# A change to a kernel

A Trainium2 kernel in Tile. Each change is traced through the code before it is run; then its result is given, and at the end why.

## The inputs

From the reference program:

~~~python
D_MODEL = 1024
BATCH = 1
SEQ = 512
DEPTH = 1
MEM_LEN = 256
EPS = 1e-6
S5_WIDTH = 512
S5_GROUP = 16
S5_GROUPS = S5_WIDTH // S5_GROUP
S5_STATE = 64
SGU_WIDTH = 1024
SGU_HEADS = 8
SGU_HEAD_DIM = SGU_WIDTH // SGU_HEADS
CHUNK = 128
XATTN_HEADS = 4
XATTN_HEAD_DIM = D_MODEL // XATTN_HEADS
D_FF = ((8 * D_MODEL // 3 + 255) // 256) * 256
OFF_U = S5_WIDTH
OFF_V = OFF_U + SGU_WIDTH
OFF_GA = OFF_V + SGU_WIDTH
OFF_GB = OFF_GA + D_MODEL
IN_COLS = OFF_GB + D_MODEL
DEPTH_2 = 2
HEAD_DIM = 64
BLOCK = 128
ROPE_THETA = 10000.0
FOX_HEADS = 8
DSA_HEADS = 8
IDX_HEADS = 4
IDX_DIM = 64
DSA_TOPK_MAX = 256
RET_HEADS = 8
SWA_Q_HEADS = 8
SWA_KV_HEADS = 2
SWA_WINDOW = 128
N_BRANCH = 4
BRANCH_WIDTH = 8 * HEAD_DIM
D_FF_2 = 2816
CONV_WIDTH = 3
N_IN = sum(COL_SIZES)
_drawn_inputs = setup_inputs
def setup_inputs(seed=0):
    out = dict(first_inputs(seed))
    for name, value in second_inputs(seed + 1).items():
        if name != "x":
            out[name + "_2"] = value
    return out
def setup_inputs(seed=0):
    import zlib
    import numpy as np
    out = dict(_drawn_inputs(seed))
    spreads = {}
    factors = {'s5_lam_re': 64.0,
     'sgu_ln_g': 6.073,
     'sgu_ln_b': 6.312,
     'sgu_bias': 3.577,
     'xattn_norm_g': 8.0,
     'mem_norm_g': 6.455,
     'forget_bias_2': 31.544,
     'ret_norm_2': 5.306,
     'attn_sinks_2': 59.47,
     'conv_b_2': 4.88,
     'final_norm_2': 7.737,
     'ffn_norm_g': 6.608,
     'ffn_norm_2': 3.678}
    for name, (base, spread) in spreads.items():
        noise = np.random.default_rng([zlib.crc32(name.encode()), seed]).standard_normal(out[name].shape)
        drawn = base * np.exp(spread * noise) if base else spread * noise
        out[name] = __import__('jax').numpy.asarray(drawn.astype(out[name].dtype))
    for name, factor in factors.items():
        out[name] = (out[name] * factor).astype(out[name].dtype)
    return out
~~~

## The kernel

This version passes the check below. Parts that the changes do not touch are left out, as marked.

~~~python
import math
from contextlib import ExitStack
import numpy as np
import concourse.bass as bass
import concourse.tile as tile
from concourse import mybir
F32 = mybir.dt.float32
F32R = mybir.dt.float32r
AF = mybir.ActivationFunctionType
ALU = mybir.AluOpType
AX = mybir.AxisListType
PSUM = bass.MemoryType.PSUM
DRAM = bass.MemoryType.DRAM
P = 128
S = 512
D = 1024
KT = D // P
MEM = 256
EPS = 1e-6
NEG = -1e30
NFF = 22
FF_GROUPS = (6, 6, 5, 5)
NL = 2
CHUNKS = 4
MAGIC = 12582912.0
LEAD, RATE = (8, 3, 3, 3), 2
NSLOT = 52
NSLOT2 = 12
NTMP = 10
LO_MIX1, LO_MEM, LO_MIX2, LO_FFN = 1000, 2, 1000, 0
INV_FREQ = (
    1.0, 0.7498942017555237, 0.5623413324356079, 0.4216965138912201,
    0.3162277638912201, 0.23713736236095428, 0.17782793939113617, 0.1333521455526352,
    0.10000000149011612, 0.07498941570520401, 0.05623412877321243, 0.04216964915394783,
    0.03162277862429619, 0.0237137358635664, 0.017782794311642647, 0.01333521492779255,
    0.009999999776482582, 0.007498942315578461, 0.005623413249850273, 0.0042169648222625256,
    0.003162277862429619, 0.0023713738191872835, 0.0017782794311642647, 0.0013335214462131262,
    0.0010000000474974513, 0.0007498941849917173, 0.000562341301701963, 0.00042169648804701865,
    0.0003162277862429619, 0.0002371373848291114, 0.00017782794020604342, 0.0001333521504420787,
)
VEC = {}
_n = 0
# ... lines 43 to 51 left out
NVEC = _n
CST = {}
_n = 0
for _name, _w in (
    ("ident", 128), ("ones", 128), ("maskc", 512), ("maskw", 256), ("gC", 4),
    ("zeta", 8), ("sel4", 8), ("cos", 512), ("sin", 512), ("tri", 512), ("dmT", 1024), ("xi", 512),
):
    CST[_name] = (_n, _n + _w)
    _n += _w
NCST = _n
class Builder:
    def __init__(self, ctx, tc, I, O, start, stop, dbg):
        self.ctx, self.tc, self.nc = ctx, tc, tc.nc
        self.I, self.O = I, O
        self.start, self.stop, self.dbg = start, stop, dbg
        self.n = 0
        self.bg, self.bg2 = [], []
        self.lo_every, self.n_lo = 0, 0
        pool = lambda name, bufs, **k: ctx.enter_context(tc.tile_pool(name=name, bufs=bufs, **k))
        self.cst = pool("cst", 1)
        self.wp = pool("wp", 3)
        self.gp = pool("gp", 1)
        self.ps = pool("ps", 1, space=PSUM)
        self.dram = pool("dram", 1, space=DRAM)
    def nm(self, s):
        self.n += 1
        return f"{s}_{self.n}"
    def t(self, pool, shape, tag, dt=F32, bufs=None):
        kw = {} if bufs is None else {"bufs": bufs}
        return pool.tile(list(shape), dt, name=self.nm(tag), tag=tag, **kw)
    def g(self, dt=F32, n=None):
        x = self.gp.tile([P, S], dt, name=self.nm("g"), tag="g", bufs=NSLOT)
        return x if n is None else x[:, :n]
    def g2(self, dt=F32):
        return self.ap.tile([P, S], dt, name=self.nm("h"), tag="h", bufs=NSLOT2)
    def tmp(self, dt=F32):
        return self.gp.tile([P, S], dt, name=self.nm("tmp"), tag="tmp", bufs=NTMP)
    def bank(self, tag):
        bufs = {"mm": 4, "sc": 3, "pv": 1}[tag]
        return self.ps.tile([P, 512], F32, name=self.nm("ps" + tag), tag=tag, bufs=bufs)
    def tt(self, out, a, b, op, eng=None):
        (eng or self.nc.vector).tensor_tensor(out, a, b, op)
    def mul(self, out, a, b, eng=None):
        self.tt(out, a, b, ALU.mult, eng)
    def add(self, out, a, b, eng=None):
        self.tt(out, a, b, ALU.add, eng)
    def sub(self, out, a, b, eng=None):
        self.tt(out, a, b, ALU.subtract, eng)
    def act(self, out, in_, func, **k):
        self.nc.scalar.activation(out, in_, func, **k)
    def vec(self, name, i=None):
        a, b = VEC[name]
        return self.vt[:, a:b] if i is None else self.vt[:, a + i:a + i + 1]
    def cs(self, name):
        a, b = CST[name]
        return self.ct[:, a - self.ct0:b - self.ct0]
    def cload(self, name, i=0, long=False):
        x = self.g() if long else self.tmp()
        a = CST[name][0] + i * S
        self.nc.sync.dma_start(x, self.I["cst"][:, a:a + S])
        return x
    def pump(self, n=1):
        for q in (self.bg2, self.bg):
            for _ in range(n if q is self.bg else 1):
                while q:
                    try:
                        next(q[0])
                        break
                    except StopIteration:
                        q.pop(0)
    def drain(self, *gens):
        for g in gens:
            for q in (self.bg, self.bg2):
                if g in q:
                    q.remove(g)
            for _ in g:
                pass
    def debug(self, name, ap):
        if name in self.dbg:
            self.nc.sync.dma_start(self.O[name], ap)
    def split(self, hi, lo, src, scale=None, eng=None):
        nc = self.nc
        if scale is None:
            nc.scalar.copy(hi, src)
            self.sub(lo, src, hi.bitcast(F32), eng)
        else:
            self.act(hi, src, AF.Copy, scale=scale)
            nc.vector.scalar_tensor_tensor(lo, src, scale, hi.bitcast(F32), ALU.mult, ALU.subtract)
    def raw(self, src, width):
        raw = self.t(self.wp, [P, 1024], "raw", bufs=2)
        self.nc.sync.dma_start(raw[:, :width], src)
        return raw
    def weights(self, src, width, raw=None):
        raw = raw or self.raw(src, width)
        hi = self.t(self.wp, [P, 1024], "hi", F32R)
        lo = self.t(self.wp, [P, 1024], "lo", F32R)
        self.n_lo += 1
        pool = self.lo_every and self.n_lo % self.lo_every != 0
        self.split(hi[:, :width], lo[:, :width], raw[:, :width], eng=self.nc.gpsimd if pool else None)
        return hi, lo
    def mm3(self, out, sh, sl, mh, ml, start, stop):
        mm = self.nc.tensor.matmul
        mm(out, sh, mh, start=start, stop=False)
        mm(out, sh, ml, start=False, stop=False)
        mm(out, sl, mh, start=False, stop=stop)
    def gemm_b(self, ps, w, x, start=True, stop=True, off=0):
        hi, lo = w
        for k, (xh, xl) in enumerate(x):
            a = off + k * P
            self.mm3(ps, hi[:, a:a + P], lo[:, a:a + P], xh, xl,
                     start and k == 0, stop and k == len(x) - 1)
    def gemm_a(self, src, x, ncol, units, ntok=S):
        nt = ntok // P
        banks = [self.bank("mm") for _ in range(nt)]
        per = len(x) // units
        for u in range(units):
            hi, lo = self.weights(src[u], per * ncol)
            for c in range(nt):
                for k in range(per):
                    xh, xl = x[u * per + k]
                    sl = slice(c * P, (c + 1) * P)
                    self.mm3(banks[c][:, :ncol], xh[:, sl], xl[:, sl],
                             hi[:, k * ncol:(k + 1) * ncol], lo[:, k * ncol:(k + 1) * ncol],
                             u == 0 and k == 0, u == units - 1 and k == per - 1)
        return banks
    def rms_prep(self, xs, gname, n, gain=None):
        out = []
        acc = self.tmp()[:, :n]
        for k, x in enumerate(xs):
            if n <= S // 2:
                both = self.g(F32R)
                xh, xl = both[:, :n], both[:, n:2 * n]
            else:
                xh, xl = self.g(F32R), self.g(F32R)
            self.split(xh, xl, x, scale=self.vec(gname, k))
# ... lines 187 to 189 left out
    def square_sum(self, acc, x, k, g=None):
        kw = {} if g is None else {"scale": g}
        if k == 0:
            self.act(acc, x, AF.Square, **kw)
        else:
            sq = self.tmp()[:, :acc.shape[1]]
            self.act(sq, x, AF.Square, **kw)
            self.add(acc, acc, sq, self.nc.gpsimd if k < KT - 2 else None)
    def column_sums(self, acc, n):
        bk = self.bank("sc")
        for c in range(n // P):
            self.nc.tensor.matmul(bk[:, c:c + 1], acc[:, c * P:(c + 1) * P], self.ones[:, 0:1],
                                  start=True, stop=True)
        return bk[:, :n // P]
    def rstd_of(self, acc, n):
        rc = self.t(self.gp, [P, n // P], f"rc{n}", bufs=2)
        self.act(rc, self.column_sums(acc, n), AF.Sqrt, scale=1.0 / D, bias=self.eps)
        self.nc.vector.reciprocal(rc, rc)
        return self.to_row(rc, n), rc
    def to_row(self, rc, n):
        dg = self.tmp()[:, :n]
        for c in range(n // P):
            self.nc.vector.tensor_scalar(dg[:, c * P:(c + 1) * P], self.ident, rc[:, c:c + 1], None,
                                         ALU.mult)
        bk = self.bank("sc")
        self.nc.tensor.matmul(bk[:, :n], self.ones, dg, start=True, stop=True)
        rb = self.g(F32, n)
        self.nc.scalar.copy(rb, bk[:, :n])
        return rb
    def run(self):
        nc, I = self.nc, self.I
# ... lines 221 to 227 left out
        self.xd = self.dram.tile([KT, P, S], F32, name="xd")
        if self.start == "all":
            with ExitStack() as st:
                self.mp = st.enter_context(self.tc.tile_pool(name="mp", bufs=1))
# ... lines 232 to 237 left out
            self.ffn1()
            if self.stop == "ffn1":
                return
            self.final1()
            if self.stop == "block1":
                return
        else:
            self.x = [self.g() for d in range(KT)]
            for d in range(KT):
                nc.sync.dma_start(self.x[d], I["xin"][d])
        self.block2()
    def mix1(self):
        nc, I = self.nc, self.I
        self.rate, self.lo_every = 1, LO_MIX1
        xa_d = self.dram.tile([S, 512], F32, name="xa_d")
        banks = [self.bank("mm") for _ in range(CHUNKS)]
        x, xs = [], [self.g() for _ in range(KT)]
        raws = [None] * 4
        for k in range(KT):
            nc.sync.dma_start(xs[k], I["xT"][k])
            if k in (1, 3):
                raws[k // 2] = self.raw(I["w_xa"][k // 2], 1024)
        self.lo_every = 0
        for u in range(4):
            for k in (2 * u, 2 * u + 1):
                xh, xl = self.g(F32R), self.g(F32R)
                self.split(xh, xl, xs[k], scale=self.vec("g_mix", k))
                x.append((xh, xl))
            hi, lo = self.weights(I["w_xa"][u], 1024, raws[u])
            if u == 3:
                acc = self.tmp()
# ... lines 269 to 271 left out
            for c in range(CHUNKS):
                for k in range(2):
                    xh, xl = x[2 * u + k]
                    sl = slice(c * P, (c + 1) * P)
                    ws = slice(k * 512, (k + 1) * 512)
                    self.mm3(banks[c], xh[:, sl], xl[:, sl], hi[:, ws], lo[:, ws],
                             u == 0 and k == 0, u == 3 and k == 1)
        self.lo_every = LO_MIX1
        for c in range(CHUNKS):
            o = self.tmp()
            self.act(o, banks[c], AF.Copy, scale=self.rc[:, c:c + 1])
            nc.sync.dma_start(xa_d[c * P:(c + 1) * P], o)
        s5 = self.s5(xa_d)
        self.bg.append(s5)
        self.pump(10)
        zv = [[self.g() for _ in range(2)] for _ in range(CHUNKS)]
        for hf in range(2):
            banks = self.gemm_a(I["w_zv"][hf], x, 512, 4)
            for c in range(CHUNKS):
                self.act(zv[c][hf], banks[c], AF.Gelu_apprx_tanh, scale=self.rc[:, c:c + 1])
            self.pump(6)
        for c in range(CHUNKS):
            st = self.t(self.mp, [P, 2, 6], "bnst", bufs=2)
# ... lines 295 to 305 left out
        for hf in range(2):
            nc.sync.dma_start(ws[hf], I["sgu_w"][:, hf * 512:(hf + 1) * 512])
            nc.sync.dma_start(bs[hf], I["sgu_bias"][hf * 512:(hf + 1) * 512].partition_broadcast(P))
        yb = []
        for h in range(8):
            ps = self.bank("mm")
# ... lines 312 to 315 left out
            w = ws[h // 4][:, h % 4 * P:h % 4 * P + P]
            pb = self.bank("sc")
            nc.tensor.matmul(pb[:, :P], self.ones, w, start=True, stop=True)
            bias = self.t(self.mp, [P, P], "sgub", bufs=2)
            nc.vector.scalar_tensor_tensor(bias, pb[:, :P], self.vec("ln_b", h),
                                           bs[h // 4][:, h % 4 * P:h % 4 * P + P], ALU.mult, ALU.add)
            pm = self.bank("pv")
            for c in range(CHUNKS):
                nc.tensor.matmul(pm[:, c * P:(c + 1) * P], zv[c][h // 4][:, h % 4 * P:h % 4 * P + P], w,
# ... lines 325 to 333 left out
            self.split(yh, yl, y)
            yb.append((yh, yl))
            self.pump(4)
        self.merged = [self.g() for _ in range(KT)]
        for d in range(KT):
            t = self.gate1(I["w_gb"][d], x, self.tmp())
            self.pump(4)
            ps = self.bank("mm")
            self.gemm_b(ps, self.weights(I["w_proj_b"][d], KT * P), yb)
            nc.vector.scalar_tensor_tensor(self.merged[d], t, 1.0, ps, ALU.add, ALU.mult)
            self.pump(4)
        self.drain(s5)
        s5 = self.s5_out()
        self.bg.append(s5)
        ga = []
        for d in range(KT):
            ga.append(self.gate1(I["w_ga"][d], x, self.g()))
            self.pump(2)
            if d == 2:
                m, fin = self.memory_norm()
# ... lines 354 to 357 left out
        self.vx = [[self.g() for _ in range(2)] for _ in range(2)]
        self.drain(s5)
        self.memory_v(m, rm[1], 0)
        ys = self.ys5h
# ... lines 362 to 388 left out
    def gate1(self, src, x, g):
        ps = self.bank("mm")
        self.gemm_b(ps, self.weights(src, KT * P), x)
        self.mul(g, ps, self.rb)
        self.act(g, g, AF.Tanh, scale=0.5)
        return g
    def memory_norm(self):
        ms = []
        for d in range(0, KT, 2):
            both = self.tmp()
            ms += [both[:, :MEM], both[:, MEM:]]
            for k in (d, d + 1):
                self.nc.sync.dma_start(ms[k], self.I["memT"][k])
        return self.rms_prep(ms, "g_mem", MEM)
    def memory_k(self, m, rb):
        I = self.I
        self.kx = [self.g() for _ in range(4)]
        for n in range(KT):
            ps = self.bank("mm")[:, :MEM]
            self.gemm_b(ps, self.weights(I["w_k"][n], KT * P), m)
            with self.tc.high_priority():
                self.mul(self.kx[n // 2][:, n % 2 * MEM:(n % 2 + 1) * MEM], ps, rb)
            self.pump(1)
    def memory_v(self, m, rc, hf):
        banks = self.gemm_a(self.I["w_v"][hf], m, 512, 4, MEM)
        for t in range(2):
            self.act(self.vx[t][hf], banks[t], AF.Copy, scale=rc[:, t:t + 1])
    def cmul(self, outr, outi, ar, ai, br, bi, shape, eng=None, neg_im=False):
        n = math.prod(shape)
        pat = " ".join(f"a{i}" for i in range(len(shape)))
# ... lines 419 to 432 left out
    def s5(self, xa_d):
        nc, I, mp = self.nc, self.I, self.mp
        V, G = nc.vector, nc.gpsimd
        mm = nc.tensor.matmul
# ... lines 437 to 444 left out
        PR, PI = self.t(mp, [P, 9, 32], "s5pr"), self.t(mp, [P, 9, 32], "s5pi")
# ... lines 446 to 481 left out
        PW = [self.t(mp, [P, 8, 32], f"s5pw{z}") for z in range(2)]
        PC = [self.t(mp, [P, 8, 32], f"s5pc{z}") for z in range(2)]
# ... lines 484 to 494 left out
        U = []
        xav = xa_d.rearrange("(j s) f -> j s f", s=8)
        for hf in range(2):
            X0 = self.t(mp, [64, 8, 256], "b8", bufs=2)
            nc.sync.dma_start(X0, xav[:, :, hf * 256:(hf + 1) * 256])
            X = self.t(mp, [64, 16, P], "b8", bufs=2)
# ... lines 501 to 509 left out
        H = self.t(mp, [P, 64, 2, 32], "s5h")
        sgc = [P, G4, 8, 16]
        v4 = lambda a: a.rearrange("p (g s c) -> p g s c", g=G4, s=8)
        def wide(tab, e):
            return tab[:, :, e * G4:(e + 1) * G4].rearrange("p s g -> p g s")[:, :, :, None].to_broadcast(sgc)
        def narrow(tab, e):
            return r3(tab)[:, e * G4:(e + 1) * G4][:, :, None, :].to_broadcast(sgc)
        for e in range(8):
            W = [self.tmp(), self.tmp()]
            self.cmul(v4(W[0]), v4(W[1]), wide(PW[0], e), wide(PW[1], e), narrow(Br, e), narrow(Bi, e),
                      (G4, 8, 16))
            WT = []
# ... lines 522 to 550 left out
    def s5_out(self):
        nc, I, mp = self.nc, self.I, self.mp
        V, G = nc.vector, nc.gpsimd
        mm = nc.tensor.matmul
# ... lines 555 to 560 left out
        for q in range(4):
            if q % 2 == 0:
                h1 = self.t(mp, [48, 16, P], "b8", bufs=2)
                h0 = self.t(mp, [48, 16, 16], "s5h0")
                CX = []
                for e4 in range(4):
                    e = q * 2 + e4
                    CC = [self.g(), self.g()]
# ... lines 569 to 571 left out
                    BB = []
# ... lines 573 to 598 left out
                zd = self.dram.tile([16, 16, 15, 16], F32, name=f"zd{q}")
# ... lines 600 to 609 left out
            for hf in range(2):
# ... lines 611 to 618 left out
                for g in range(G4):
                    out = zb[hf * 64:(hf + 1) * 64, g * P:(g + 1) * P]
                    u = U[q][:, (hf * G4 + g) * 64:(hf * G4 + g + 1) * 64]
                    CC = CX[e % 4]
# ... lines 623 to 651 left out
        nc, I = self.nc, self.I
# ... lines 653 to 669 left out
    def xhead(self, h, q, o):
        nc = self.nc
        mm = nc.tensor.matmul
        pts = []
        for cp in range(2):
# ... lines 675 to 684 left out
            for c2 in range(2):
                sl = slice(c2 * MEM, (c2 + 1) * MEM)
                self.act(pt[:, sl], ps[:, sl], AF.Exp, scale=0.0625, bias=st[:, c2:c2 + 1],
                         accum_out=st[:, 2 + c2:3 + c2])
            nc.vector.reciprocal(st[:, 2:4], st[:, 2:4])
            for c2 in range(2):
                sl = slice(c2 * MEM, (c2 + 1) * MEM)
                nc.vector.tensor_scalar(pt[:, sl], pt[:, sl], st[:, 2 + c2:3 + c2], None, ALU.mult)
            pts.append(pt)
        yield
        yield
        ptT = []
        for pt in pts:
            tr = self.bank("sc")
            for m in range(2):
                for c2 in range(2):
                    a = c2 * MEM + m * P
                    nc.tensor.transpose(tr[:, (m * 2 + c2) * P:(m * 2 + c2 + 1) * P], pt[:, a:a + P],
                                        self.ident)
            ptT.append(self.tmp())
            nc.scalar.copy(ptT[-1], tr)
        yield
        for i in range(2):
            pv = self.bank("pv")
            for cp in range(2):
                for m in range(2):
                    mm(pv[:, cp * 256:(cp + 1) * 256],
                       self.vx[m][h // 2][:, h % 2 * 256 + i * P:h % 2 * 256 + (i + 1) * P],
                       ptT[cp][:, m * 256:(m + 1) * 256], start=m == 0, stop=m == 1)
            yh, yl = self.g(F32R), self.g(F32R)
            self.split(yh, yl, pv)
            o[2 * h + i] = (yh, yl)
        yield
    def ffn1(self):
        nc, I = self.nc, self.I
# ... lines 720 to 759 left out
        self.act(r1, self.column_sums(a1, S), AF.Sqrt, scale=1.0 / D, bias=self.eps)
# ... lines 761 to 774 left out
    def block2(self):
        nc, tc = self.nc, self.tc
        ap = self.ctx.enter_context(tc.tile_pool(name="ap", bufs=1))
        self.ap = ap
        a, b = CST["maskc"][0], CST["sel4"][1]
        self.ct0 = a
        self.ct = self.t(ap, [P, b - a], "cst2")
        nc.sync.dma_start(self.ct, self.I["cst"][:, a:b])
        for l in range(NL):
# ... lines 784 to 790 left out
    def finish(self):
        nc = self.nc
        acc = self.tmp()
        for k in range(KT):
            self.square_sum(acc, self.x[k], k)
            self.act(self.x[k], self.x[k], AF.Copy, scale=self.vec("g_fin2", k))
        rb, _ = self.rstd_of(acc, S)
        for k in range(KT):
            self.mul(self.x[k], self.x[k], rb, nc.gpsimd if k % 3 == 2 else None)
            nc.sync.dma_start(self.O["out"][k], self.x[k])
    def project(self, src, x):
        bk = self.bank("mm")
        self.gemm_b(bk, self.weights(src, KT * P), x)
        return bk
    def rope(self, bk, o):
        nc = self.nc
        xs = self.tmp()
        for k in range(4):
            nc.scalar.copy(xs[k * 32:k * 32 + 32], bk[(k ^ 1) * 32:(k ^ 1) * 32 + 32])
        self.mul(o, bk, self.cosR)
        self.mul(xs, xs, self.sinR, nc.gpsimd)
        self.add(o, o, xs)
        return o
    def stack_q(self, o):
        q = [self.g(F32R) for _ in range(2)]
        for i in range(2):
            r, z = slice(i * 64, i * 64 + 64), slice(64 - i * 64, 128 - i * 64)
            self.nc.scalar.copy(q[i][r], o[r])
            self.sub(q[i][z], o[r], q[i][r].bitcast(F32))
        return q
    def stack_k(self, o):
        hh, ll = [self.g(F32R) for _ in range(2)], [self.g(F32R) for _ in range(2)]
        for i in range(2):
            r, z = slice(i * 64, i * 64 + 64), slice(64 - i * 64, 128 - i * 64)
            self.nc.scalar.copy(hh[i][r], o[r])
            self.nc.scalar.copy(hh[i][z], o[r])
            for w in (r, z):
                self.sub(ll[i][w], o[r], hh[i][r].bitcast(F32))
        return hh, ll
    def attend(self, ys, pair, score, mask, init, value, blocks, sinks=None):
        nc = self.nc
        pv = None
        pend = None
        for c in list(range(CHUNKS)) + [None]:
            nxt = None
            if c is not None:
                bl = blocks(c)
                nk = len(bl) * P
                pt = [self.t(self.ap, [P, S], "prob", bufs=5) for _ in range(2)]
                nmx = self.t(self.ap, [P, 2], "nmx", bufs=4)
                sm = self.t(self.ap, [P, 2], "sm", bufs=4)
                for i in range(2):
                    ps = self.bank("sc")
                    score(i, c, ps[:, :nk], bl[0] * P, nk)
                    nc.vector.tensor_tensor_reduce(
                        pt[i][:, :nk], ps[:, :nk], mask(c), -0.125, init(i), ALU.add, ALU.min,
                        nmx[:, i:i + 1])
                yield
                for i in range(2):
                    self.act(pt[i][:, :nk], pt[i][:, :nk], AF.Exp, scale=-1.0,
                             bias=nmx[:, i:i + 1], accum_out=sm[:, i:i + 1])
                if sinks is not None:
                    es = self.t(self.ap, [P, 2], "es", bufs=4)
                    self.add(es, sinks(pair), nmx)
                    self.act(es, es, AF.Exp)
                    self.add(sm, sm, es)
                nc.vector.reciprocal(sm, sm)
                for i in range(2):
                    nc.vector.tensor_scalar(pt[i][:, :nk], pt[i][:, :nk], sm[:, i:i + 1], None,
                                            ALU.mult)
                nxt = (c, bl, pt)
                yield
            if pend is not None:
                pc, bl, pt = pend
                if pv is None:
                    pv = self.bank("pv")
                n = len(bl)
                tt = []
                for i in range(2):
                    tr = self.bank("sc")
                    for j in range(n):
                        nc.tensor.transpose(tr[:, j * P:(j + 1) * P], pt[i][:, j * P:(j + 1) * P],
                                            self.ident)
                    ptT = self.t(self.ap, [P, S], "probT", bufs=3)
                    nc.scalar.copy(ptT[:, :n * P], tr[:, :n * P])
                    tt.append(ptT)
                yield
                for j, b in enumerate(bl):
                    for i in range(2):
                        nc.tensor.matmul(pv[i * 64:(i + 1) * 64, pc * P:(pc + 1) * P],
                                         value(i, b), tt[i][:, j * P:(j + 1) * P],
                                         start=j == 0, stop=j == n - 1)
                yield
            pend = nxt
        yh, yl = self.g(F32R), self.g(F32R)
        self.split(yh, yl, pv)
        ys[pair] = (yh, yl)
        yield
    def fox_bias(self, l, msc):
        nc, ap = self.nc, self.ap
        n4 = [P, CHUNKS, 8]
        f = self.t(ap, n4, "ff")
        a = self.t(ap, n4, "fa")
        self.add(f, msc[:, :, 196:204], self.vec(f"fb{l}")[:, None, :].to_broadcast(n4))
        self.nc.vector.scalar_tensor_tensor(a, f, -1.0, f, ALU.mult, ALU.min)
        self.act(a, a, AF.Exp)
        self.act(a, a, AF.Ln, bias=1.0)
        nc.vector.tensor_scalar(f, f, 0.0, None, ALU.min)
        self.sub(f, f, a)
        tri, sel = self.cload("tri"), self.cs("sel4")
        self.fq, self.fk = [], []
        for hg in range(2):
            fe = self.tmp()
            nc.gpsimd.memset(fe, 0.0)
            fe = fe.rearrange("p (c i r) -> p c i r", c=CHUNKS, i=4)
            nc.gpsimd.tensor_copy(fe[:, :, :, 0:4],
                                  f[:, :, hg * 4:hg * 4 + 4, None].to_broadcast([P, CHUNKS, 4, 4]))
            bk = self.bank("sc")
            for c in range(CHUNKS):
                nc.tensor.matmul(bk[:, c * P:S], fe[:, c].rearrange("p i r -> p (i r)"),
                                 tri[:, :S - c * P], start=c == 0, stop=c == CHUNKS - 1)
            f8, fh, fl = self.tmp(), self.tmp(F32R), self.tmp()
            nc.vector.tensor_scalar(f8, bk, 8.0, None, ALU.mult)
            nc.scalar.copy(fh, f8)
            self.sub(fl, f8, fh.bitcast(F32))
            for z, lst in ((0, self.fq), (4, self.fk)):
                r, u = self.g(F32R), self.tmp()
                nc.vector.tensor_scalar(u, fl, sel[:, z + 1:z + 2], sel[:, z + 2:z + 3], ALU.mult, ALU.add)
                nc.vector.scalar_tensor_tensor(r, fh.bitcast(F32), sel[:, z:z + 1], u, ALU.mult, ALU.add)
                lst.append(r)
    def maskc(self, c):
        return self.cs("maskc")[:, S - (c + 1) * P:S]
    def fox_pair(self, ys, pair, pq, pk, va):
        nc, ap = self.nc, self.ap
        tq, tk = self.tmp(), self.tmp()
        self.mul(tk, pk, self.rb)
# ... lines 927 to 935 left out
        def score(i, c, ps, k0, nk):
            r = slice(i * 64, i * 64 + 64)
            h = 2 * pair + i
            qs = slice(c * P, (c + 1) * P)
            mm = nc.tensor.matmul
            mm(ps, q[i][:, qs], kk[i][:, k0:k0 + nk], start=True, stop=False)
            mm(ps, q[i][r, qs], kl[r, k0:k0 + nk], start=False, stop=False)
            r = slice(h % 4 * 32, h % 4 * 32 + 4)
            mm(ps, self.fq[h // 4][r, qs], self.fk[h // 4][r, k0:k0 + nk], start=False, stop=True)
        return self.attend(ys, pair, score, self.maskc, lambda i: 3e38,
                           lambda i, b: va[b][:, pair * P + i * 64:pair * P + i * 64 + 64],
                           lambda c: list(range(c + 1)))
    def rope_pair(self, ys, pair, q, hh, ll, mask, init, value, blocks, sinks=None):
        nc = self.nc
        def score(i, c, ps, k0, nk):
            qs = slice(c * P, (c + 1) * P)
            r = slice(i * 64, i * 64 + 64)
            nc.tensor.matmul(ps, q[i][:, qs], hh[:, k0:k0 + nk], start=True, stop=False)
            nc.tensor.matmul(ps, q[i][r, qs], ll[r, k0:k0 + nk], start=False, stop=True)
        return self.attend(ys, pair, score, mask, init, value, blocks, sinks)
    def select(self, si, hh, ll, msc):
        nc, ap = self.nc, self.ap
        wi = self.t(ap, [P, CHUNKS, 4], "wi")
        nc.vector.tensor_scalar(wi, msc[:, :, 192:196], 0.0625, None, ALU.mult)
        self.masks = {}
        for c in range(1, CHUNKS):
            nk = (c + 1) * P
            sc = self.g(F32, nk)
            for h in range(4):
                ps = self.bank("sc")
                r = slice(h % 2 * 64, h % 2 * 64 + 64)
                nc.tensor.matmul(ps[:, :nk], si[h][:, c * P:(c + 1) * P], hh[:, :nk],
                                 start=True, stop=False)
                nc.tensor.matmul(ps[:, :nk], si[h][r, c * P:(c + 1) * P], ll[r, :nk],
                                 start=False, stop=True)
                w = wi[:, c, h:h + 1]
                if h == 0:
                    nc.vector.tensor_scalar(sc, ps[:, :nk], 0.0, w, ALU.max, ALU.mult)
                else:
                    r = self.tmp()
                    self.act(r[:, :nk], ps[:, :nk], AF.Relu)
                    nc.vector.scalar_tensor_tensor(sc, r[:, :nk], w, sc, ALU.mult, ALU.add)
            self.add(sc[:, c * P:nk], sc[:, c * P:nk], self.cs("maskc")[:, 384:512])
            self.masks[c] = sc
            yield
        m8 = self.t(ap, [P, 8], "m8", bufs=3)
        for r in range(16):
            for c in range(1, CHUNKS):
                sc = self.masks[c]
                m8 = self.t(ap, [P, 8], "m8", bufs=3)
                nc.vector.max(m8, sc)
                nc.vector.match_replace(sc, m8, sc, -3.0e38)
            yield
        for c in range(1, CHUNKS):
            sc = self.masks[c]
            nc.vector.tensor_scalar(sc, sc, -1e37, NEG, ALU.is_gt, ALU.mult)
        yield
    def retain(self, ys, q, k, vc, sg):
        nc, ap = self.nc, self.ap
        mm = nc.tensor.matmul
        v3 = [P, 8, 64]
        dmT = [self.cload("dmT", g, True).rearrange("p (h n) -> p h n", h=4) for g in range(2)]
        xi = self.cload("xi", 0, True).rearrange("p (j n) -> p j n", j=4)
        gC = self.cs("gC")[:, :, None].to_broadcast([P, 4, P])
        zeta = self.cs("zeta")[:, :, None].to_broadcast(v3)
        R = None
        y8 = []
        mv = self.t(ap, [P, CHUNKS, 8, 2], "rmv")
        for c in range(CHUNKS):
            cs = slice(c * P, (c + 1) * P)
            at = []
            for g in range(2):
                ps = self.bank("sc")
                r = slice(g * 64, g * 64 + 64)
                for j in range(4):
# ... lines 1011 to 1013 left out
                at.append(a)
            yield
            py = self.bank("pv")
            if c:
                qx = self.tmp().rearrange("p (h n) -> p h n", h=4)
                for j in range(4):
                    self.mul(qx[:, j], q[j][:, cs], xi[:, j], nc.gpsimd)
            for j in range(4):
                if c:
                    mm(py[:, j * P:(j + 1) * P], qx[:, j], R[:, j], start=True, stop=False,
                       skip_group_check=True)
                for i in range(2):
                    h = 2 * j + i
                    mm(py[:, h * 64:(h + 1) * 64], at[i][:, j], vc[c][:, h * 64:h * 64 + 64],
                       start=not c, stop=True, skip_group_check=True)
            yield
            if c < CHUNKS - 1:
                tr = self.bank("sc")
                for j in range(4):
                    nc.tensor.transpose(tr[:, j * P:(j + 1) * P], k[j][:, cs], self.ident)
                kz = self.tmp().rearrange("p (h d) -> p h d", h=8)
                self.mul(kz, tr.rearrange("p (h d) -> p h d", h=8), zeta)
                yield
                kz = kz.rearrange("p h d -> p (h d)")
                pr = self.bank("sc")
                for j in range(4):
                    mm(pr[:, j * P:(j + 1) * P], kz[:, j * P:(j + 1) * P],
# ... lines 1041 to 1043 left out
                if c == 0:
                    nc.gpsimd.memset(Rn, 0.0)
                    for i in range(2):
                        r = slice(i * 64, i * 64 + 64)
                        nc.vector.tensor_copy(Rn[r, :, r], pr[r, :, r])
                else:
                    self.mul(Rn, R, gC, nc.gpsimd)
                    for i in range(2):
                        r = slice(i * 64, i * 64 + 64)
                        self.add(Rn[r, :, r], Rn[r, :, r], pr[r, :, r])
                R = Rn
                yield
            y = self.tmp().rearrange("p (h d) -> p h d", h=8)
            nc.scalar.copy(y, py.rearrange("p (h d) -> p h d", h=8))
            y8.append(y)
            yield
            for h in range(8):
                st = self.t(ap, [P, 6], "rst", bufs=8)
                nc.vector.bn_stats(st, y[:, h])
                nc.vector.bn_aggr(mv[:, c, h], st)
            yield
        rs = self.t(ap, [P, CHUNKS, 8], "rrs")
        self.act(rs, mv[:, :, :, 1], AF.Sqrt, bias=self.eps)
        nc.vector.reciprocal(rs, rs)
        yield
        for c, y in enumerate(y8):
            cs = slice(c * P, (c + 1) * P)
# ... lines 1071 to 1074 left out
            self.mul(y2, y2, sg[c])
            yield
            tr = self.bank("sc")
            for j in range(4):
                nc.tensor.transpose(tr[:, j * P:(j + 1) * P], y2[:, j * P:(j + 1) * P], self.ident)
# ... lines 1080 to 1082 left out
            for j in range(4):
                self.split(ys[j][0][:, cs], ys[j][1][:, cs], tr[:, j * P:(j + 1) * P])
            yield
    def natural(self, src, x, out, ncol, units=4, scale=True):
        banks = self.gemm_a(src, x, ncol, units)
        self.pump(self.rate)
        for c in range(CHUNKS):
            self.act(out[c][:, :ncol], banks[c][:, :ncol], AF.Copy, scale=self.rc[:, c:c + 1])
    def branch(self, l, n, y, x, first, gens=(), lead=3):
        nc = self.nc
        gs = []
        def gate(d):
            bk = self.bank("mm")
            self.gemm_b(bk, self.weights(self.I["w_gates"][l, n, d], KT * P), x)
            g = self.merged[d] if first else self.tmp()
            self.mul(g, bk, self.rb)
            self.act(g, g, AF.Tanh, scale=0.5)
            gs.append(g)
            self.pump(self.rate)
        for d in range(lead):
            gate(d)
        self.drain(*gens)
        wb = None
        for d in range(KT):
            if d + lead < KT:
                gate(d + lead)
            if d % 2 == 0:
                wb = self.weights(self.I["w_branch"][l, n, d // 2], 1024)
            bb = self.bank("mm")
            self.gemm_b(bb, wb, [y[j] for j in range(4)], off=(d % 2) * 512)
            g = gs[d]
            nc.vector.scalar_tensor_tensor(g, g, 1.0, bb, ALU.add, ALU.mult)
            if not first:
                self.add(self.merged[d], self.merged[d], g, nc.gpsimd)
            self.pump(self.rate)
    def out_proj(self, src, xd, m=None, scale=0.5, late=0):
        nc = self.nc
        if m is None:
            m = []
            for d in range(KT):
                xh, xl = self.g(F32R), self.g(F32R)
                self.split(xh, xl, self.merged[d])
                m.append((xh, xl))
        self.x = [None] * KT
        early = []
        if late:
            n = KT - late
            for d in range(2):
                ps, w = self.bank("mm"), self.weights(src[d], KT * P)
                self.gemm_b(ps, w, m[:n], stop=False)
                early.append((ps, w))
                self.pump(2)
            self.drain(*list(self.bg))
        for d in range(KT):
            if d < len(early):
                ps, w = early[d]
                self.gemm_b(ps, w, m[n:], start=False, off=n * P)
            else:
                ps = self.bank("mm")
                self.gemm_b(ps, self.weights(src[d], KT * P), m)
            xr = self.g()
            nc.sync.dma_start(xr, xd[d])
            nc.vector.scalar_tensor_tensor(xr, ps, scale, xr, ALU.mult, ALU.add)
            self.x[d] = xr
    def mix2(self, l):
        nc, ap, I = self.nc, self.ap, self.I
        self.rate, self.lo_every = 1, LO_MIX2
        wr = I["w_rope"][l]
        if self.x is None:
            x, fin = self.normed
        else:
            x, fin = self.rms_prep(self.x, f"g_attn{l}", S)
            for d in range(KT):
                nc.sync.dma_start(self.xd[d], self.x[d])
        b0 = self.project(wr[0], x)
        self.rb, self.rc = fin()
        self.cosR, self.sinR = self.g(), self.g()
        self.mul(self.cosR, self.cload("cos"), self.rb, nc.gpsimd)
        self.mul(self.sinR, self.cload("sin"), self.rb, nc.gpsimd)
        self.merged = [self.g2() for d in range(KT)]
        proj = lambda n: self.rope(self.project(wr[n], x), self.tmp())
        hh, ll = self.stack_k(self.rope(b0, self.tmp()))
        si = self.stack_q(proj(2)) + self.stack_q(proj(3))
        msc = self.t(ap, [P, CHUNKS, 204], "msc")
        self.natural(I["w_misc"][l], x, [msc[:, c] for c in range(CHUNKS)], 204, 2)
        sel = self.select(si, hh[1], ll[1], msc)
        self.bg2.append(sel)
        self.rate = 4
        va = [self.g2() for _ in range(CHUNKS)]
        self.natural(I["w_va"][l], x, va, 512)
        self.fox_bias(l, msc)
        ya, yb, yc, yd = {}, {}, {}, {}
        ga, gb, gd = [], [], []
        for j in range(4):
            bk = self.project(I["w_fox"][l, 4 + j], x)
            self.pump(self.rate)
            bq = self.project(I["w_fox"][l, j], x)
            ga.append(self.fox_pair(ya, j, bq, bk, va))
            self.bg.append(ga[-1])
            self.pump(self.rate)
        kd, kdl = self.stack_k(proj(1))
        nsk = self.t(ap, [P, 8], "nsk")
        nc.vector.tensor_scalar(nsk, self.vec(f"sink{l}"), -1.0, None, ALU.mult)
        for j in range(4):
            o = proj(8 + j)
            hg = j // 2
            gd.append(self.rope_pair(
                yd, j, self.stack_q(o), kd[hg], kdl[hg],
                lambda c: self.cs("maskw")[:, 128:] if c == 0 else self.cs("maskw"),
                lambda i, j=j: nsk[:, 2 * j + i:2 * j + i + 1],
                lambda i, b, hg=hg: msc[:, b, 64 + hg * 64:128 + hg * 64],
                lambda c: [c] if c == 0 else [c - 1, c],
                lambda j: self.vec(f"sink{l}")[:, 2 * j:2 * j + 2]))
            self.bg.append(gd[-1])
            self.pump(self.rate)
        self.branch(l, 0, ya, x, True, ga, LEAD[0])
        for j in range(4):
            o = proj(4 + j)
            if j == 0:
                self.drain(sel)
            gb.append(self.rope_pair(yb, j, self.stack_q(o), hh[0], ll[0],
                                     lambda c: self.maskc(c) if c == 0 else self.masks[c],
                                     lambda i: 3e38, lambda i, b: msc[:, b, 0:64],
                                     lambda c: list(range(c + 1))))
            self.bg.append(gb[-1])
            self.pump(self.rate)
        self.rate = RATE
        self.branch(l, 3, yd, x, False, gd, LEAD[3])
        vc = [self.g2() for _ in range(CHUNKS)]
        self.natural(I["w_vc"][l], x, vc, 512)
        sg = [self.g() for _ in range(CHUNKS)]
        rn = self.g()
        nc.sync.dma_start(rn, I["ret_norm"][l].partition_broadcast(P))
        banks = self.gemm_a(I["w_gc"][l], x, 512, 4)
        for c in range(CHUNKS):
            g = sg[c]
            th = self.tmp()
            self.act(g, banks[c], AF.Copy, scale=self.rc[:, c:c + 1])
            self.act(th, g, AF.Tanh, scale=0.5)
            nc.vector.scalar_tensor_tensor(g, th, 1.0, g, ALU.add, ALU.mult)
            nc.vector.scalar_tensor_tensor(g, g, 0.5, rn, ALU.mult, ALU.mult)
            self.pump(self.rate)
        q, k = [], []
        for lst, base in ((k, 12), (q, 16)):
            for j in range(4):
                lst.append(self.rope(self.project(wr[base + j], x), self.g()))
                self.pump(self.rate)
        gc = self.retain(yc, q, k, vc, sg)
        self.bg.append(gc)
        self.branch(l, 1, yb, x, False, gb, LEAD[1])
        self.branch(l, 2, yc, x, False, [gc], LEAD[2])
        self.out_proj(I["w_out2"][l], self.xd)
    def ffn2(self, l):
        nc, ap, I = self.nc, self.ap, self.I
        x, fin = self.rms_prep(self.x, f"g_ffn{l}", S)
        cw, cb = self.vec(f"cw{l}"), self.vec(f"cb{l}")
        self.lo_every = LO_FFN
        j = 0
        late = None
        for gi, G in enumerate(FF_GROUPS):
            hs = []
            for _ in range(G):
                c2 = []
                for half in range(2):
                    n = half * NFF + j
                    ps = self.bank("mm")
                    self.gemm_b(ps, self.weights(I["w_up2"][l, n], KT * P), x)
                    if n == 0:
                        rb = fin()[0]
                    u, o = self.tmp(), self.tmp()
                    self.mul(u, ps, rb)
                    self.act(o, u, AF.Identity, scale=cw[:, 88 + n:89 + n], bias=cb[:, n:n + 1])
                    for sh in (1, 2):
                        w = cw[:, (2 - sh) * 44 + n:(2 - sh) * 44 + n + 1]
                        nc.vector.scalar_tensor_tensor(o[:, sh:], u[:, :S - sh], w, o[:, sh:],
                                                       ALU.mult, ALU.add)
                    c2.append(o)
                th = self.tmp()
                self.act(th, c2[0], AF.Tanh, scale=0.5)
                nc.vector.scalar_tensor_tensor(th, th, 1.0, c2[0], ALU.add, ALU.mult)
                self.mul(th, th, c2[1], nc.gpsimd)
                yh, yl = self.g(F32R), self.g(F32R)
                self.split(yh, yl, th)
                hs.append((yh, yl))
                j += 1
                if late:
                    self.down(I["w_down2"][l], *late)
                    late = None
            late = gi, hs
        self.down(I["w_down2"][l], *late)
    def down(self, src, gi, hs):
        G = len(hs)
        off = sum(FF_GROUPS[:gi]) * P
        for d in range(KT):
            ps = self.bank("mm")
            self.gemm_b(ps, self.weights(src[d][:, off:off + G * P], G * P), hs)
            self.nc.vector.scalar_tensor_tensor(self.x[d], ps, 0.5, self.x[d], ALU.mult, ALU.add)
def build(tc, I, O, start="all", stop=None, dbg=()):
    with ExitStack() as ctx:
        Builder(ctx, tc, I, O, start, stop, dbg).run()
def _pack_b(w, cols=None):
    w = np.asarray(w)
    if cols is not None:
        w = w[:, cols]
    k, n = w.shape
    return np.ascontiguousarray(
        w.reshape(k // P, P, n // P, P).transpose(2, 1, 0, 3)).reshape(n // P, P, k)
def _pack_b2(w):
    a = _pack_b(w)
    n, _, k = a.shape
    return np.ascontiguousarray(a.reshape(n // 2, 2, P, k).transpose(0, 2, 1, 3)).reshape(n // 2, P, 2 * k)
def _pack_a(w, cols, units):
    w = np.asarray(w)[:, cols]
    k, n = w.shape
    per = k // P // units
    return np.ascontiguousarray(w.reshape(units, per, P, n).transpose(0, 2, 1, 3)).reshape(units, P, per * n)
def _cols8(g):
    return np.asarray(g).reshape(-1, P).T
def _constants():
# ... lines 1302 to 1313 left out
    m[:, 384:] = np.where(i[None, :] > i[:, None], f(NEG), f(0))
    put("maskc", m)
    j = np.arange(256)
    put("maskw", np.where((j[None] > i[:, None]) & (j[None] <= i[:, None] + P), f(0), f(NEG)))
# ... lines 1318 to 1328 left out
    put("xi", np.repeat(xi.reshape(4, 2, 1, P), 64, 2).transpose(1, 2, 0, 3).reshape(P, 512))
    gc = np.exp(f(P) * lg).astype(f)
    put("gC", np.repeat(gc.reshape(4, 2, 1), 64, 2).transpose(1, 2, 0).reshape(P, 4))
    put("zeta", np.exp((P - 1 - i).astype(f)[:, None] * lg[None, :]) * f(0.125))
    return t
def _layout(a):
    r = lambda b, n: list(range(b, b + n))
    o = {}
    vt = np.zeros((P, NVEC), np.float32)
# ... lines 1338 to 1398 left out
def kernel(**inputs):
    import concourse.bacc as bacc
    from concourse.bass_utils import run_bass_kernel_spmd
    arrays = _layout({k: np.asarray(v) for k, v in inputs.items()})
    nc = bacc.Bacc("TRN2", target_bir_lowering=False, num_devices=1)
    I = {k: nc.dram_tensor(k, v.shape, F32, kind="ExternalInput").ap() for k, v in arrays.items()}
    O = {"out": nc.dram_tensor("out", (KT, P, S), F32, kind="ExternalOutput").ap()}
    with tile.TileContext(nc, schedule_with_timeline_sim=True) as tc:
        build(tc, I, O)
    r = run_bass_kernel_spmd(nc, [arrays], core_ids=[0])
    out = np.asarray(r.results[0]["out"])
    return np.ascontiguousarray(out.reshape(D, S).T).reshape(1, S, D)
~~~

## The check

Each version is built for the chip and then run in the instruction-level simulator with its race detector on. The run must end, and the outputs must be finite and agree with the reference within bounds. A version can fail by a data race, a semaphore race, a deadlock, NaN or inf, wrong values, a read of memory that it has not written, or a refusal by the build. The simulator fills memory that was never written with NaN and refuses most reads of bytes that still belong to an earlier tile. Tile gives a tile its slot at its first write; tiles of one tag take their slots in the order in which the code first writes them, while other ready work may be reordered; a deadlock over slots is found when the kernel is built.

## Change 1, to the kernel above

~~~diff
--- before.py
+++ after.py
@@ -23,8 +23,9 @@
 NL = 2
 CHUNKS = 4
 MAGIC = 12582912.0
-LEAD, RATE = (8, 3, 3, 3), 2
-NSLOT = 52
+LEAD, RATE, RATE2 = (8, 3, 3, 3), 2, 2
+NSLOT = 48
+NPROB, NPROBT = 8, 4
 NSLOT2 = 12
 NTMP = 10
 LO_MIX1, LO_MEM, LO_MIX2, LO_FFN = 1000, 2, 1000, 0
@@ -87,7 +88,7 @@
     def tmp(self, dt=F32):
         return self.gp.tile([P, S], dt, name=self.nm("tmp"), tag="tmp", bufs=NTMP)
     def bank(self, tag):
-        bufs = {"mm": 4, "sc": 3, "pv": 1}[tag]
+        bufs = {"mm": 3, "sc": 3, "pv": 2}[tag]
         return self.ps.tile([P, 512], F32, name=self.nm("ps" + tag), tag=tag, bufs=bufs)
     def tt(self, out, a, b, op, eng=None):
         (eng or self.nc.vector).tensor_tensor(out, a, b, op)
@@ -112,13 +113,14 @@
         return x
     def pump(self, n=1):
         for q in (self.bg2, self.bg):
-            for _ in range(n if q is self.bg else 1):
+            for i in range(n if q is self.bg else RATE2):
                 while q:
+                    z = q[i % min(len(q), 2)]
                     try:
-                        next(q[0])
+                        next(z)
                         break
                     except StopIteration:
-                        q.pop(0)
+                        q.remove(z)
     def drain(self, *gens):
         for g in gens:
             for q in (self.bg, self.bg2):
@@ -160,9 +162,11 @@
             a = off + k * P
             self.mm3(ps, hi[:, a:a + P], lo[:, a:a + P], xh, xl,
                      start and k == 0, stop and k == len(x) - 1)
+    def four(self):
+        return [self.bank("mm"), self.bank("mm"), self.bank("mm"), self.bank("pv")]
     def gemm_a(self, src, x, ncol, units, ntok=S):
         nt = ntok // P
-        banks = [self.bank("mm") for _ in range(nt)]
+        banks = self.four()[:nt] if nt > 2 else [self.bank("mm") for _ in range(nt)]
         per = len(x) // units
         for u in range(units):
             hi, lo = self.weights(src[u], per * ncol)
@@ -250,7 +254,7 @@
         nc, I = self.nc, self.I
         self.rate, self.lo_every = 1, LO_MIX1
         xa_d = self.dram.tile([S, 512], F32, name="xa_d")
-        banks = [self.bank("mm") for _ in range(CHUNKS)]
+        banks = self.four()
         x, xs = [], [self.g() for _ in range(KT)]
         raws = [None] * 4
         for k in range(KT):
@@ -836,9 +840,9 @@
             if c is not None:
                 bl = blocks(c)
                 nk = len(bl) * P
-                pt = [self.t(self.ap, [P, S], "prob", bufs=5) for _ in range(2)]
-                nmx = self.t(self.ap, [P, 2], "nmx", bufs=4)
-                sm = self.t(self.ap, [P, 2], "sm", bufs=4)
+                pt = [self.t(self.ap, [P, S], "prob", bufs=NPROB) for _ in range(2)]
+                nmx = self.t(self.ap, [P, 2], "nmx", bufs=8)
+                sm = self.t(self.ap, [P, 2], "sm", bufs=8)
                 for i in range(2):
                     ps = self.bank("sc")
                     score(i, c, ps[:, :nk], bl[0] * P, nk)
@@ -850,7 +854,7 @@
                     self.act(pt[i][:, :nk], pt[i][:, :nk], AF.Exp, scale=-1.0,
                              bias=nmx[:, i:i + 1], accum_out=sm[:, i:i + 1])
                 if sinks is not None:
-                    es = self.t(self.ap, [P, 2], "es", bufs=4)
+                    es = self.t(self.ap, [P, 2], "es", bufs=8)
                     self.add(es, sinks(pair), nmx)
                     self.act(es, es, AF.Exp)
                     self.add(sm, sm, es)
@@ -871,7 +875,7 @@
                     for j in range(n):
                         nc.tensor.transpose(tr[:, j * P:(j + 1) * P], pt[i][:, j * P:(j + 1) * P],
                                             self.ident)
-                    ptT = self.t(self.ap, [P, S], "probT", bufs=3)
+                    ptT = self.t(self.ap, [P, S], "probT", bufs=NPROBT)
                     nc.scalar.copy(ptT[:, :n * P], tr[:, :n * P])
                     tt.append(ptT)
                 yield
@@ -985,7 +989,7 @@
                 m8 = self.t(ap, [P, 8], "m8", bufs=3)
                 nc.vector.max(m8, sc)
                 nc.vector.match_replace(sc, m8, sc, -3.0e38)
-            yield
+                yield
         for c in range(1, CHUNKS):
             sc = self.masks[c]
             nc.vector.tensor_scalar(sc, sc, -1e37, NEG, ALU.is_gt, ALU.mult)
~~~

### Trace

1. The diff, hunk by hunk.
- Constants: `RATE2 = 2`; tag `g` goes from 52 to 48 slots; `NPROB, NPROBT = 8, 4`.
- `bank`: PSUM tag `mm` 4 to 3, `pv` 1 to 2, `sc` stays 3.
- `pump`: `bg2` advances twice a call; the step index `i` picks `q[i % min(len(q), 2)]`, so two generators alternate.
- `four()` and `gemm_a`: for `nt > 2` three `mm` banks and one `pv` bank.
- `mix1`: the first four banks come from `four()`.
- `attend`: `prob` 5 to 8, `nmx`, `sm`, `es` 4 to 8, `probT` 3 to 4, all in pool `ap`.
- `select`: the `yield` moves inside the `c` loop of the `max`/`match_replace` rounds.

2. PSUM total. 3 + 3 + 2 = 8 tiles of `[P, 512]` fp32, 2 KiB each, which is the 8 banks the Trainium skill (PSUM — Partial Sum Buffer) gives per partition. It fits exactly.

3. SBUF. A `[P, S]` fp32 tile is 2 KiB a partition. `g` gives back 4 × 2 = 8 KiB; `prob` takes 3 × 2 = 6 KiB and `probT` 2 KiB. The `[P, 2]` tags add twelve small padded slots. The full sum cannot be formed, since `mp` and other tiles are in left-out lines; net growth is those twelve slots.

4. `select`. Old steps: 3 + 16 + 1 = 20; new: 3 + 48 + 1 = 52, two a pump. The instruction order inside the generator is the same. Its readers come after `self.drain(sel)` at `j == 0` of the `gb` loop, so `self.masks[c]` is complete before `rope_pair` for `yb` is created. It holds no `pv` or `mm` tile. The values are unchanged.

5. `mm` with three slots. `gemm_a` now needs three live `mm` plus one `pv`. `out_proj` with `late` holds two `mm` tiles across a drain, `fox` holds `bk` and `bq`: two of three. The third is free in the printed lines. The callers that pass `late` are left out.

6. How long does `attend` hold `pv`? It is first written by `nc.tensor.matmul(pv[i * 64:(i + 1) * 64, pc * P:(pc + 1) * P], ...)` and last read by `self.split(yh, yl, pv)`. Steps of one generator: c=0 gives 2 yields; c=1, 2, 3 give 4 each; c=None gives 2; the split gives 1. Total 17, and the 18th `next` raises `StopIteration`. The first `pv` write is step 6, the release follows step 17. `retain` holds `py` from its second step of a chunk to `nc.scalar.copy(y, py...)`.

7. The question: can two generators each hold a `pv` slot when `natural` asks `four()` for a third? The pumping of `mix2` is counted with A0..A3 for `ga`, D0..D3 for `gd`, B0..B3 for `gb`. The count assumes `fox_pair` does not pump in its left-out lines 927 to 935.

8. Fox loop, rate 4. After appending A0: A0=4; next pump A0=8. With A1: order i=0..3 gives A0, A1, A0, A1. A0/A1 run 10/2, 12/4, 14/6, 16/8. After A3 is appended: i=0 A0=17; i=1 A1=9; i=2 A0 stops, q=[A1,A2,A3], index 0 gives A1=10; i=3 A2=1. The four `gd` pumps give A1=12, 14, 16 with A2=3, 5, 7; then A1=17, A2=8, A1 removed, A2=9, A3=1. A2 first writes `pv` while only A1 holds one: two live, within two slots.

9. `branch(l, 0, ..., LEAD[0]=8)`, rate 4, eight gate pumps. A2/A3: 11/3, 13/5, 15/7; then A2=16, A3=8, A2=17, A3=9; then A2 removed, A3=10, D0=1, A3=11, D0=2; then 13/4, 15/6, 17/8. The drain ends A3. The d loop has eight more pumps with q=[D0..D3]: D0/D1 10/2, 12/4, 14/6, 16/8; then D0=17, D1=9, D0 removed, D1=10, D2=1; then 12/3, 14/5, 16/7.

10. The `gb` loop, four pumps of 4. First: D1=17, D2=8, D1 removed, D2=9, D3=1. Then D2/D3 11/3, 13/5, 15/7. q=[D2,D3,B0..B3].

11. `self.rate = RATE` (2), `branch(l, 3, ..., lead=3)`. Gate pumps: 16/8, 17/9; third: D2 removed, D3=10, B0=1. `self.drain(*gens)` finishes D3. The d loop: eight pumps in its body, and `gate(d + lead)` for d=0..4 adds five, thirteen pumps of 2. Each gives i=0 to B0 and i=1 to B1. At the end B0=14, B1=13.

12. Both are past step 6 and short of step 17, so both `pv` slots are held by tiles already written and still to be read. If the count were off by one or two steps, both would still lie between 6 and 16. The next lines are `vc = [self.g2() ...]` and `self.natural(I["w_vc"][l], x, vc, 512)`. In `natural`, `banks = self.gemm_a(...)` comes before `self.pump(self.rate)`, so the fourth bank, tag `pv`, is first written in unit u=0, c=3, before B0 or B1 advance.

13. What releases a `pv` slot? B0 must run step 15 onward: `tr = self.bank("sc")` with transposes for pc=3, the `ptT` copies, the last matmuls, then the split. Tile may reorder ready work, so the blocked matmul alone closes nothing; the question is whether these later tiles queue behind it by tag.
- `sc`, `probT`: `gemm_a` writes neither, so B0's step 15 and 16 are not behind it.
- Step 17: `yh, yl = self.g(F32R), self.g(F32R)`. Tag `g` tiles written between: B0's step 15 is pumped inside `natural`. Then `nc.sync.dma_start(rn, ...)` writes `rn`, independent. Then `gemm_a(I["w_gc"]...)` with a further `four()`, then `self.act(g, banks[c], ...)` for `sg[0]`, pump (B0=16), `sg[1]`, pump (B0=17, the split).

14. So `yh` of B0 is first written after `sg[0]` and `sg[1]` in tag `g`. `sg[0]` reads `banks[0]` of the `w_gc` product, which needs all four units of its weights, tags `hi` and `lo` of pool `wp` with 3 slots. Those come in tag order after the four units of `w_vc`. Each `w_vc` unit is read by the c=3 matmuls into the `pv` bank, which has no slot. Units 0, 1, 2 of `w_vc` fill the three `hi` slots and are never released; unit 3 gets none. Hence `banks[0]` of `w_vc` never reaches `stop`, the three `mm` slots stay held, and `sg[0]` is never written.

15. The cycle: the `pv` bank of `w_vc` needs B0's or B1's slot; B0's split needs `yh`, behind `sg[0]` in tag `g`; B1's split is later still; `sg[0]` needs the `w_gc` product, behind `w_vc` in `hi` and `mm`; `w_vc` needs its `pv` bank. In the old code `four` banks were all `mm` and one generator at a time held the single `pv`.

16. Remaining places. `NSLOT = 48` could add an earlier slot cycle in `mix1`, as could alternation with `xhead`; the deciding lines of `xattn`, `s5_out` and `mix1` are left out. Either would be the same kind of failure. `prob` needs at most 4 a generator, 8 for two; `probT` 2 each, 4 for two.

17. Weighing. No value, operand or memory access changes; Tile orders conflicting accesses to its tiles. The slot cycle of step 15 rests on printed lines and on first-write order within tags, and holds on every schedule. A space refusal is possible but not shown, growth being small. The forecast is a deadlock found when the kernel is built.

Verdict before the run: it deadlocks (chance of passing: 4 in 100).

### Result

The version deadlocked.

~~~text
DeadlockException: Deadlock detected!
Tile hi_2453_11546 (needed by I-11548, InstTensorCopy from kernel.py::137) is waiting for a slot of tag 'hi' of pool 'wp' (bufs=3); all of that tag's slots are held by hi_2444_11456, hi_2447_11486, hi_2450_11516.
Tile raw_2471_11638 (needed by I-11639, InstDMACopy from kernel.py::144) is waiting for a slot of tag 'raw' of pool 'wp' (bufs=2); all of that tag's slots are held by raw_2452_11544, raw_2468_11608.
Tile pspv_2442_11453 (needed by I-11478, InstMatmult from kernel.py::156) is waiting for a slot of tag 'pv' of pool 'ps' (bufs=2); all of that tag's slots are held by pspv_2355_11083, pspv_2365_11133.
Tile probT_2581_12188 (needed by I-12189, InstTensorCopy from kernel.py::879) is waiting for a slot of tag 'probT' of pool 'ap' (bufs=4); all of that tag's slots are held by probT_2536_11972, probT_2538_11976, probT_2547_12028, probT_2549_12032.
Tile pssc_2592_12249 (needed by I-12250, InstMatmult from kernel.py::876) is waiting for a slot of tag 'sc' of pool 'ps' (bufs=3); all of that tag's slots are held by pssc_2580_12185, pssc_2582_12190, pssc_2590_12244.
If the tiles on a line above must be live at the same time, raise bufs= for their tag or give some of them another tag.
  line 1410, in kernel: with tile.TileContext(nc, schedule_with_timeline_sim=True) as tc:
~~~

## Trying a fix

Steps 12 to 15 found this fault: `pspv_2442_11453` waits behind `pspv_2355_11083` and `pspv_2365_11133`, while three `hi` tiles block `hi_2453_11546`. The fourth bank in `mix2` needs a tag that no generator holds across a `yield`: `sc`. The `w_gc` call has the same slip.

~~~diff
--- before.py
+++ after.py
@@ -163,9 +163,9 @@
             self.mm3(ps, hi[:, a:a + P], lo[:, a:a + P], xh, xl,
                      start and k == 0, stop and k == len(x) - 1)
-    def four(self):
-        return [self.bank("mm"), self.bank("mm"), self.bank("mm"), self.bank("pv")]
-    def gemm_a(self, src, x, ncol, units, ntok=S):
+    def four(self, last="pv"):
+        return [self.bank("mm"), self.bank("mm"), self.bank("mm"), self.bank(last)]
+    def gemm_a(self, src, x, ncol, units, ntok=S, last="pv"):
         nt = ntok // P
-        banks = self.four()[:nt] if nt > 2 else [self.bank("mm") for _ in range(nt)]
+        banks = self.four(last)[:nt] if nt > 2 else [self.bank("mm") for _ in range(nt)]
         per = len(x) // units
         for u in range(units):
@@ -1089,5 +1089,5 @@
             yield
     def natural(self, src, x, out, ncol, units=4, scale=True):
-        banks = self.gemm_a(src, x, ncol, units)
+        banks = self.gemm_a(src, x, ncol, units, last="sc")
         self.pump(self.rate)
         for c in range(CHUNKS):
@@ -1218,5 +1218,5 @@
         rn = self.g()
         nc.sync.dma_start(rn, I["ret_norm"][l].partition_broadcast(P))
-        banks = self.gemm_a(I["w_gc"][l], x, 512, 4)
+        banks = self.gemm_a(I["w_gc"][l], x, 512, 4, last="sc")
         for c in range(CHUNKS):
             g = sg[c]
~~~

Printed steps of `attend`, `select` and `retain` read their `sc` tiles before yielding, so one long-lived `sc` bank leaves two slots, enough in program order. At most two attention generators are started, matching `pv`, `prob` and `probT`. Tag `g` peaks near 45 of 48 after `w_vc`. Block one keeps `pv`, whose tiles the message does not list. Left-out tiles in `retain` and the SBUF total remain the risk, a modest one. Chance of passing: 84 in 100.

The patched version passed the check.

The run confirms that block two builds and passes with `sc` as the fourth bank, though it was not run on a chip. The patch cures the fault and keeps the change, giving up one `sc` slot during those products. "that no generator holds across a `yield`" is a guess for `retain`: the left-out lines 1011 to 1013 hide the reader of its `ps`. No run tested the `w_gc` edit alone. No other printed place needs mending.

## Why change 1 failed

A slot cycle arises when every slot of a tag is held and none of the holders can be released before the tile that waits for a slot, for example through data, the first-write order of some tag or the full slots of another tag. The message shows the full `pv` and `hi` tags. It names no tile of tag `g`, so the link from the holders' splits back to `w_vc` is read from the code's first-write order. Before the change, `gemm_a` took `mm` banks only and `next(q[0])` stepped one attention generator at a time, so the single `pv` slot was never asked for by both.

On a chip. The build stops while the instructions are being ordered, so no program exists and nothing reaches a chip.

The trace in hindsight. Step 12 decided it: both `pv` slots are held when `four()` takes a third. The counts B0=14 and B1=13 recount correctly, and step 13's order stands, since the `w_gc` call does not pump inside the product. Step 7 rested on `fox_pair`'s left-out lines, steps 5 and 16 on left-out callers and `mix1`. The pass of the patched version answers step 16 and the space doubt of step 17: `NSLOT = 48`, `prob` and `probT` were left as the change set them, and neither another slot cycle nor a space refusal appeared.

To carry over. When a change lends a tag to another user or lets more generators interleave, count that tag's live tiles at each point where the new user first writes, stepping the generators by hand. Then check whether the holders' releases sit behind the blocked user, for example through data, the first-write order of some tag or the full slots of another tag.
